# A change to a kernel

A Trainium2 kernel in raw Bass. Each change is traced through the code before it is run; then its result is given, and at the end why.

## The inputs

From the reference program:

~~~python
D_MODEL = 1024
BATCH = 1
SEQ = 512
DEPTH = 2
CHUNK = 64
N_A_LAYERS = DEPTH // 2
N_B_LAYERS = DEPTH - N_A_LAYERS
A_HEADS = 8
A_DQK = D_MODEL // 16
A_DV = D_MODEL // 8
A_QK = A_HEADS * A_DQK
A_V = A_HEADS * A_DV
A_IN = 2 * A_QK + 2 * A_V + 2 * A_HEADS
B_HEADS = 16
B_DH = D_MODEL // B_HEADS
B_DIM = B_HEADS * B_DH
LEFT_CHUNKS = 8
BAND = (LEFT_CHUNKS + 1) * CHUNK
MAX_REL = 256
N_REL = 2 * MAX_REL + 1
D_FF = -(-8 * D_MODEL // (3 * 256)) * 256
EPS = 1e-6
NEG_INIT = -1e30
DEPTH_2 = 1
HEAD_DIM = 64
DA_HEADS = 4
DA_QK = DA_HEADS * 2 * HEAD_DIM
DA_V = DA_HEADS * 2 * HEAD_DIM
NA_HEADS = 8
NA_W = NA_HEADS * HEAD_DIM
GRID_W = 64
NA_ROWS = 8
NA_COLS = 16
Q_BLOCK = 128
D_FF_2 = int(math.ceil(8 * D_MODEL / 3 / 256) * 256)
IN_COLS = 2 * DA_QK + DA_V + 3 * NA_W + 2 * D_MODEL
NEG = -1e30
_drawn_inputs = setup_inputs
def setup_inputs(seed=0):
    out = dict(first_inputs(seed))
    for name, value in second_inputs(seed + 1).items():
        if name != "x":
            out[name + "_2"] = value
    return out
def setup_inputs(seed=0):
    import zlib
    import numpy as np
    out = dict(_drawn_inputs(seed))
    spreads = {}
    factors = {'b_rel_bias': 3.807,
     'kv_norm_g': 3.245,
     'lambda_q1_2': 8.0,
     'subln_w_2': 3.631,
     'rpb_2': 4.007,
     'post_mix_w_2': 3.373,
     'pre_ffn_w_2': 3.435,
     'post_ffn_w_2': 4.84}
    for name, (base, spread) in spreads.items():
        noise = np.random.default_rng([zlib.crc32(name.encode()), seed]).standard_normal(out[name].shape)
        drawn = base * np.exp(spread * noise) if base else spread * noise
        out[name] = __import__('jax').numpy.asarray(drawn.astype(out[name].dtype))
    for name, factor in factors.items():
        out[name] = (out[name] * factor).astype(out[name].dtype)
    return out
~~~

## The kernel

This version passes the check below. Parts that the changes do not touch are left out, as marked.

~~~python
import math
from contextlib import ExitStack
import concourse.bass as bass
from concourse import mybir
F32 = mybir.dt.float32
F32R = mybir.dt.float32r
ACT = mybir.ActivationFunctionType
ALU = mybir.AluOpType
P = 128
S = 512
D = 1024
DT = D // P
TT = S // P
EPS = 1e-6
CHUNK = 64
A_HEADS, A_DQK, A_DV = 8, 64, 128
B_HEADS, DH = 16, 64
# ... lines 18 to 21 left out
DA_HEADS = 4
# ... lines 23 to 26 left out
SCALE = DH ** -0.5
# ... lines 28 to 35 left out
FIRST_BLOCK, LAST_BLOCK = (0, 0, 1, 2), (2, 3, 4, 4)
# ... lines 37 to 39 left out
def plan():
# ... lines 41 to 44 left out
    for name in ("v0", "q0", "k0", "o0", "w1", "q1", "k1", "w2", "w3"):
# ... lines 46 to 48 left out
    for f in range(3):
# ... lines 50 to 67 left out
        for half, kt in enumerate(HALVES):
# ... lines 69 to 71 left out
            else:
                add(f"down{f}{half}", "rows", 6, kt=kt)
# ... lines 74 to 86 left out
PIECES = (((4, 4, 4), (4, 4, 4)), ((4, 4, 2), (2, 4, 4)))
def weights_of(stage, i=0):
    if stage.kind == "rows":
# ... lines 90 to 95 left out
class Stream:
# ... lines 97 to 110 left out
    def part(self, step, i, of):
        if step >= len(self.steps):
            return []
        mine = self.steps[step]
        return mine[len(mine) * i // of:len(mine) * (i + 1) // of]
    def gates(self, step, blocks):
        both = [blocks[b] for b in self.out[step] if blocks[b].kind in ("gate", "wide") and b == blocks[b].b0 + blocks[b].blocks - 1]
        return [int(s.name[3]) for s in both]
    def step_of(self, b):
        return next((s for s, e in enumerate(self.ended) if b in e), -1)
    def splits(self, step):
        last = self.first + len(self.blocks)
        ended = [self.first - 1] if step == -1 else self.ended[step] if step < len(self.ended) else []
        found = [b + 2 for b in ended if b + 2 <= last]
        if self.own:
            found = [c for b in found for c in ({last - 1: [b, last], last: [last + 1]}.get(b, [b]))]
        return found
A_PAIRS, A_PHASES = A_HEADS // 2, 6
A_RATE = [6, 7, 7, 7, 7, 9] * 4 + [10, 10]
B_STEPS = 4 * B_HEADS // 2
B_RATE = [8] * 6 + [6] * 12 + [5] * 14 + [9] * 2
# ... lines 132 to 143 stand in the diff
    return u >= DA_STEPS and (width(u) <= 2 * P or u >= DA_STEPS + TT)
def turn_place(a, n, together=True):
    if a == 0 or not together:
        return 6, 0
    return (6, n * P) if n <= 2 else (7, 0)
def build(nc, x, a_w_in, a_b_gate, a_g_head, a_w_out, b_w_q, b_rel_bias, b_w_o, kv_norm_g, w_kv,
# ... lines 150 to 157 left out
    with ExitStack() as ctx:
        def sem(name):
            return ctx.enter_context(nc.semaphore(name))
        def sb(name, shape, dt=F32):
# ... lines 162 to 184 left out
        def at(name, kb, shape, dt=F32):
            return nc.alloc_sbuf_tensor_at(name, shape, dt, offset=region_base + int(kb * KB))
        work = at("work", 64, [P, 4, S])
# ... lines 188 to 203 left out
        lrow = at("lrow", 75, [1, 4, DH])
# ... lines 205 to 262 left out
        rpt = at("rpt", 72, [P, 2, 2, 5, P])
# ... lines 264 to 278 left out
        psum = ctx.enter_context(nc.psum_tensor("psum", [P, 8, S], F32))
# ... lines 280 to 320 left out
        s_done, s_biased, s_exp, s_inv, s_prob = (sem(n) for n in ("s_done", "s_biased", "s_exp", "s_inv", "s_prob"))
        t_done, t_out, pv_done, y_hi, y_lo = (sem(n) for n in ("t_done", "t_out", "pv_done", "y_hi", "y_lo"))
# ... lines 323 to 338 left out
        c_stream = Stream(st, c_names, C_RATE)
# ... lines 340 to 346 left out
        def split_places(m):
            c, w = m // 2 % 2, m % 2
            t = slice(2 * c + 4 * w, 2 * c + 4 * w + 2)
            if m >= 4:
                return qkt[c], qkb[:, t, :], qkd[:, :, :] if m == 6 else qka[:, t, :]
            low = qkb[:, 2 + 4 * w:4 + 4 * w, :] if c == 0 else qkc[:, 2 * w:2 * w + 2, :]
            return qkt[int(m == 1)], qka[:, t, :], low
# ... lines 354 to 359 stand in the diff
        HALF = [slice(0, S // 2), slice(S // 2, S)]
        cout, up20 = st["C_out"].b0, st["up20"].b0
        OUT_W = [(wh[:, 0], wl[:, 0]), (w1h, w1l), (wh[:, 1], wl[:, 1]), (w3h, w3l)]
        OUT_ORDER = (0, 1, 2, 3, 0, 2, 1, 3)
        def part_bank(name, i):
            return 4 + 2 * ((i + (name == "A_outB")) % 2)
        def half_count(name, i):
# ... lines 367 to 377 left out
        def run_pairs(eng, stage_, step, start):
            n = stage_.blocks // 2 - 1
            if n - start > 1:
                with eng.Fori(start, n) as j:
                    step(j, 0)
                    step(j, 1)
            else:
                for j in range(start, n):
                    step(j, 0)
                    step(j, 1)
        @block.sync
        def _(sp):
            def sources(name, i):
# ... lines 391 to 399 left out
                if s.kind == "rows":
# ... lines 401 to 423 left out
                elif name[:2] == "A_":
# ... lines 425 to 445 left out
            def load_neighbour_bias(p):
# ... lines 447 to 449 left out
                else:
                    sp.wait_ge(s_biased, C_SCORE0 + 2 * (DA_STEPS + 4 * (p - 1)))
                for a in range(2):
                    for r in range(NA_ROWS):
                        src = bass.AP(rp_dram.tensor, ((2 * p + a) * 15 + r) * 16,
                                      [[5 * NA_HEADS * 240, 16], [NA_HEADS * 240, 5], [1, P]])
                        sp.dma_start(rpt[16 * r:16 * r + 16, p % 2, a], src).then_inc(rpt_in[p % 2], 16)
# ... lines 457 to 465 left out
            def load_b_stream():
                p = 2
                for m, (s, i) in enumerate(b_stream.blocks):
# ... lines 469 to 475 left out
            def load_c_stream():
# ... lines 477 to 479 left out
                for s, i in c_stream.blocks:
                    while p < NA_HEADS // 2 and c_stream.step_of(s.b0 + i - 4) + 2 >= DA_STEPS + 4 * (p - 1):
# ... lines 482 to 526 left out
            for row, v in vectors[1:]:
                n = v.shape[0] // P
                sp.dma_start(gload[row:row + n, :], v.rearrange("(a b) -> a b", b=P)).then_inc(gain_in, 16)
# ... lines 530 to 595 left out
        def _(act):
# ... lines 597 to 605 left out
            def outputs(name, b, i, par):
# ... lines 607 to 609 left out
                for a in range(2 if two else 1):
# ... lines 611 to 623 left out
                    nc.scalar.activation(work[:, buf:buf + 1, :], tile, ACT.Square).then_inc(tile_sq, 1)
# ... lines 625 to 627 left out
            def epilogue(name, b, i, par):
                s = st[name]
                if s.kind == "up":
                    t = s.h0 + i
                    act.wait_ge(h_in, t + 1)
                    nc.scalar.activation(work[:, 1, :], work[:, 0, :], ACT.Sigmoid).then_inc(h_sig, 1)
                    act.wait_ge(h_full, t + 1)
                    nc.scalar.copy(hidh[:, bass.ds(i, 1), :], work[:, 2 + par:3 + par, :]).then_inc(h_hi, 1)
                elif s.squares:
                    outputs(name, b, i, par)
            def merge_epilogue(j, par):
                act.wait_ge(m_in, j + 1)
                nc.scalar.activation(work[:, 2 * par, :], work[:, 2 * par, :], ACT.Sigmoid,
                                     bias=gains[:, bass.ds(j + BGATE2 + DT, 1)]).then_inc(m_sig, 1)
                nc.scalar.activation(za[:, bass.ds(j, 1), :], za[:, bass.ds(j, 1), :], ACT.Sigmoid,
                                     bias=gains[:, bass.ds(j + BGATE2, 1)]).then_inc(m_sig, 1)
                act.wait_ge(m_sum, j + 1)
                nc.scalar.copy(mgh[:, bass.ds(j, 1), :], work[:, 2 * par + 1:2 * par + 2, :]).then_inc(m_hi, 1)
# ... lines 646 to 649 left out
            def linear(name, norm=None, begun=False, between=None):
                s = st[name]
                def step(j, par):
# ... lines 653 to 689 left out
            def out_and_up(name, up, root_of):
# ... lines 691 to 707 left out
                nc.scalar.activation(rs[:, :], psum[:, 4, :], ACT.Ln, bias=eps[:, 0:1]).then_inc(norm_root, 1)
# ... lines 709 to 725 left out
            def gate_logarithm(c, b):
# ... lines 727 to 735 left out
                nc.scalar.activation(tmp, tmp, ACT.Ln, bias=1.0).then_inc(o_step, 1)
            def attention_a():
# ... lines 738 to 751 left out
                nc.scalar.activation(lf[:, :], lf[:, :], ACT.Ln, bias=1.0).then_inc(g_act, 1)
# ... lines 753 to 762 left out
                for s in range(len(A_RATE)):
# ... lines 764 to 766 left out
                    if j == 0 and p >= 1:
                        act.wait_ge(a_ss, p)
                        nc.scalar.activation(hss[:, :], hss[:, :], ACT.Ln, bias=eps[:, 1:2]).then_inc(a_ln, 1)
# ... lines 770 to 773 left out
                        for i in range(2 * TT):
                            nc.scalar.activation(hq[:, i, :], og[:, 2 * p - 2 + i // TT, i % TT, :], ACT.Exp,
                                                 bias=hss[:, i:i + 1]).then_inc(a_f, 1)
                    if j == 0 and p < A_PAIRS:
                        if p >= 1:
                            act.wait_ge(a_pv, p)
                        for t in range(TT):
                            for a in range(2):
                                e = 2 * p + a
                                act.wait_ge(a_gm, e + 1)
                                nc.scalar.activation(pt[:, a, t, 0:S - t * P], psum[:, 6 + a, t * P:S], ACT.Exp,
                                                     bias=ut[:, t, e:e + 1], scale=-1.0).then_inc(a_d, 1)
# ... lines 786 to 802 left out
            def attention_b():
# ... lines 804 to 813 left out
                for s in range(B_STEPS + 2):
                    if s < B_STEPS:
                        n = (s % TT + 1) * P
                        for a in range(2):
                            g = 2 * s + a
                            row = work[:, g % 4, 0:n]
# ... lines 820 to 823 left out
                    if 0 <= u < B_STEPS:
                        p, qt = divmod(u, TT)
# ... lines 826 to 835 left out
            def rows_out(g, k0, k1, qt, together):
                n, q = k1 - k0, slice(qt * P, (qt + 1) * P)
                if together and n <= 2:
                    act.wait_ge(t_done, g + 2)
                    nc.scalar.copy(bpt[:, :, k0:k1, q],
                                   psum[:, 6, 0:2 * n * P].rearrange("p (a k q) -> p a k q", a=2, q=P)).then_inc(t_out, 2)
                    return
                for a in range(2):
                    act.wait_ge(t_done, g + a + 1)
                    nc.scalar.copy(bpt[:, a, k0:k1, q],
                                   psum[:, turn_place(a, n, together)[0], 0:n * P].rearrange("p (k q) -> p k q", q=P)
                                   ).then_inc(t_out, 1)
            def root(k):
                act.wait_ge(norm_sum, k)
                nc.scalar.activation(rs[:, :], psum[:, 4, :], ACT.Sqrt, bias=eps[:, 0:1]).then_inc(norm_root, 1)
# ... lines 851 to 871 left out
            def rows(name):
                s = st[name]
                merges = merges_before(s, 0)
                for i in range(s.blocks):
# ... lines 876 to 880 left out
                    if name == "down21" and i % 3 == 2:
                        c = i // 3
                        for t in range(TT):
# ... lines 884 to 886 left out
                            nc.scalar.activation(work[:, t, :], acc[:, t, c * S:(c + 1) * S], ACT.Square,
                                                 accum_out=rowsq[:, c, t:t + 1]).then_inc(row_sq, 1)
                            if c:
                                act.wait_ge(row_bias, 1)
                                act.wait_ge(row_sq, TT + t + 1)
                                nc.scalar.activation(rowrs[:, 1, t:t + 1], rowsq[:, 1, t:t + 1], ACT.Ln,
                                                     scale=1.0 / D, bias=rowrs[:, 0, t:t + 1]).then_inc(row_ln, 1)
# ... lines 894 to 901 left out
            def mixer_out():
                merges = merges_before(st["C_out"], 0)
                def halves(h):
# ... lines 905 to 908 left out
                    for a in range(2):
# ... lines 910 to 918 left out
                        nc.scalar.activation(work[:, q % 4, 0:S // 2], src, ACT.Square).then_inc(cs_sq, 1)
                def mixer_root(h):
                    act.wait_ge(pm_sum, h + 1)
                    nc.scalar.activation(rsm[:, HALF[h]], psum[:, 4 + h, HALF[h]], ACT.Ln, bias=eps[:, 0:1]
# ... lines 923 to 925 left out
                def ffn_root(h):
                    act.wait_ge(xp_sum, h + 1)
                    nc.scalar.activation(rs[:, HALF[h]], psum[:, 6 + h, HALF[h]], ACT.Ln, bias=eps[:, 0:1]
# ... lines 929 to 931 left out
                def tiles(h, t0, t1):
                    for t in range(t0, t1):
# ... lines 934 to 939 left out
                        nc.scalar.activation(work[:, t % 4, S // 2:S], res[:, t, HALF[h]], ACT.Square).then_inc(xp_sq, 1)
# ... lines 941 to 974 left out
            def attention_c():
# ... lines 976 to 983 left out
                nc.scalar.activation(work[:, 0, :], work[:, 0, :], ACT.Sqrt, bias=eps[:, 0:1]).then_inc(fin_root, 1)
# ... lines 985 to 990 left out
                for b in c_stream.splits(-1):
                    split_of(b)
                for s in range(C_STEPS + 2):
                    if s < C_STEPS:
                        for a in range(2):
                            g = C_SCORE0 + 2 * s + a
                            row = work[:, g % 4, 0:width(s)]
                            act.wait_ge(s_biased, g + 1)
                            nc.scalar.activation(row, row, ACT.Exp, bias=rowmax[:, g:g + 1], scale=-1.0,
                                                 accum_out=rowsum[:, g:g + 1]).then_inc(s_exp, 1)
                    n, part = divmod(s, TT)
                    head = n - 1
                    if 0 <= head < DA_HEADS and part == 2:
                        act.wait_ge(d_ss, head + 1)
                        nc.scalar.activation(ss[:, :], psum[:, 6, :], ACT.Ln, bias=eps[:, 1:2]).then_inc(d_ln, 1)
                        act.wait_ge(d_ln, head + 1)
                        nc.scalar.activation(ss[:, :], ss[:, :], ACT.Exp, scale=-0.5).then_inc(d_rs, 1)
                    if 0 <= head < DA_HEADS and part == 3:
                        act.wait_ge(d_full, head + 1)
                        nc.scalar.copy(yah[:, head, :], yaw[:, head, :]).then_inc(y_hi, 1)
                    u = s - 1
                    if 0 <= u < C_STEPS:
                        qt = u % TT
                        if qt == 0 and u:
                            act.wait_ge(pv_done, C_HEAD0 + u // TT)
                        if u < DA_STEPS:
                            act.wait_ge(t_done, c_turns(u) + 1)
                            nc.scalar.copy(bpt[:, 0, :, qt * P:(qt + 1) * P],
# ... lines 1019 to 1026 stand in the diff
                            act.wait_ge(d_sq, head + 1)
                            nc.scalar.copy(ssh[:, :], ss[:, :]).then_inc(sum_hi, 1)
                        else:
                            nc.scalar.copy(natural(ybh[:, head - DA_HEADS, :]),
                                           by_block(psum[:, 7, :], True)).then_inc(y_hi, 1)
                    for b in c_stream.splits(s):
                        split_of(b)
                    for b in c_stream.ended[s - 1] if s else ():
# ... lines 1035 to 1046 left out
            def first_part(k0, k1, signal):
                nc.scalar.copy(wvh[:, k0:k1, :], wv[:, k0:k1, :]).then_inc(signal, 1)
            def first_queries(k0, k1, signal):
                nc.scalar.copy(wh[:, 1, k0 * 256:k1 * 256], stage[:, 1, k0 * 256:k1 * 256]).then_inc(signal, 1)
# ... lines 1051 to 1084 left out
            nc.scalar.activation(rst[:, :, 0:1], xsq[:, :].unsqueeze(2), ACT.Sqrt, bias=eps[:, 0:1]).then_inc(x_root, 1)
# ... lines 1086 to 1093 left out
        def _(dve):
# ... lines 1095 to 1099 left out
            def add_square(event, t, buf):
# ... lines 1101 to 1104 left out
                vec.tensor_tensor(ss[:, :], ss[:, :], work[:, buf, :], ALU.add).then_inc(ss_added, 1)
# ... lines 1106 to 1111 left out
            def outputs(name, i, par, two):
                for a in range(2 if two else 1):
# ... lines 1114 to 1123 left out
                    if name == "down11":
                        dve.wait_ge(tile_sq2, t + 1)
                        dve.wait_ge(ss2_added, t + 1)
                        vec.tensor_tensor(ss2[:, :], ss2[:, :], work[:, 2 + par, :], ALU.add).then_inc(ss2_added, 1)
            def epilogue(name, b, i, par, between=None):
# ... lines 1129 to 1139 left out
                elif name[:3] in ("C_q", "C_k"):
# ... lines 1141 to 1144 left out
                    if m >= 6:
                        dve.wait_ge(pv_done, C_HEAD0 + DA_HEADS)
# ... lines 1147 to 1153 left out
                elif name[:3] == "C_v":
# ... lines 1155 to 1185 left out
                elif s.kind == "up":
                    t = s.h0 + i
                    vec.tensor_tensor(work[:, 0, :], ps[:, 0, :], rs[:, :], ALU.mult).then_inc(h_in, 1)
                    vec.tensor_tensor(work[:, 2 + par, :], ps[:, 1, :], rs[:, :], ALU.mult).then_inc(block_out, 1)
# ... lines 1190 to 1192 left out
                    vec.tensor_tensor(work[:, 0, :], work[:, 0, :], work[:, 1, :], ALU.mult).then_inc(h_act, 1)
                    dve.wait_ge(h_act, t + 1)
                    vec.tensor_tensor(work[:, 2 + par, :], work[:, 0, :], work[:, 2 + par, :], ALU.mult).then_inc(h_full, 1)
# ... lines 1196 to 1242 left out
            def mixer_out():
                def halves(h):
                    part = ss[:, HALF[h // 4]]
                    for q in (2 * h, 2 * h + 1):
# ... lines 1247 to 1251 left out
                        vec.tensor_tensor(part, part, work[:, q % 4, 0:S // 2], ALU.add).then_inc(cs_add, 1)
# ... lines 1253 to 1265 left out
                def add_square_of(h, t):
                    y, part = 8 * h + t, ssx[:, HALF[h]]
# ... lines 1268 to 1272 left out
                    vec.tensor_tensor(part, part, work[:, t % 4, S // 2:S], ALU.add).then_inc(xp_add, 1)
# ... lines 1274 to 1306 left out
            def linear(name, norm=None, begun=False):
                s = st[name]
                def step(j, par):
# ... lines 1310 to 1371 left out
            def attention_a():
# ... lines 1373 to 1422 left out
                for s in range(len(A_RATE) + 1):
# ... lines 1424 to 1433 left out
                    def probabilities(t):
                        for a in range(2):
# ... lines 1436 to 1439 left out
                            row = pt[:, a, t, 0:n]
# ... lines 1441 to 1474 left out
            def attention_b():
# ... lines 1476 to 1484 left out
                for s in range(B_STEPS + 3):
                    p, qt = divmod(s, TT)
                    n = (qt + 1) * P
                    if s < B_STEPS:
                        if qt == 0:
                            dve.wait_ge(relb_ready, p + 1)
                        for a in range(2):
                            g = 2 * s + a
                            dve.wait_ge(s_done, g + 1)
# ... lines 1494 to 1507 left out
                    if s < B_STEPS:
# ... lines 1509 to 1512 left out
                        for a in range(2):
                            row = work[:, (g + a) % 4, 0:n]
                            vec.tensor_scalar(row, row, rowinv[:, g + a:g + a + 1], None, ALU.mult).then_inc(s_prob, 1)
# ... lines 1516 to 1530 left out
            def feed_forward(f):
# ... lines 1532 to 1536 left out
                if f == 2:
                    rows("down20")
                    linear("up21")
                    rows("down21")
# ... lines 1541 to 1546 left out
            def rows(name):
# ... lines 1548 to 1553 left out
                def to_output(t):
# ... lines 1555 to 1561 left out
                    for c in (slice(0, S), slice(S, D)) if t == TT - 1 else (slice(0, D),):
                        vec.scalar_tensor_tensor(out=result[:, t, c], in0=acc[:, t, c], scalar=rowrs[:, 1, t:t + 1],
                                                 in1=result[:, t, c], op0=ALU.mult, op1=ALU.add).then_inc(ot_out, 1)
                for i in range(s.blocks):
# ... lines 1566 to 1568 left out
                    elif s.next:
# ... lines 1570 to 1593 left out
            def both_norms(between):
                norm_scale(4)
                w = work[:, 0, :]
# ... lines 1597 to 1613 left out
            def attention_c():
# ... lines 1615 to 1630 left out
                for s in range(C_STEPS + 3):
                    n, qt = divmod(s, TT)
                    head = n - 1
                    if s < C_STEPS:
                        if s < DA_STEPS:
                            dve.wait_ge(absd_scaled, n + 1)
                        elif qt == 0:
# ... lines 1638 to 1649 stand in the diff
                            dve.wait_ge(s_done, g + 1)
                            if s >= 2:
                                dve.wait_ge(t_done, turned)
                            vec.tensor_tensor_reduce(row, scores, bias, -SCALE, 3e38, ALU.add, ALU.min,
                                                     rowmax[:, g:g + 1]).then_inc(s_biased, 1)
                        if s < DA_STEPS - 1 and qt == TT - 1:
                            dve.wait_ge(s_biased, C_SCORE0 + 2 * (s + 1))
                            vec.tensor_scalar(absd[:, :], absd[:, :], 0.25, None, ALU.mult).then_inc(absd_scaled, 1)
                    if qt == 3 and 0 <= head < DA_HEADS:
                        dve.wait_ge(d_rs, head + 1)
                        vec.scalar_tensor_tensor(out=yaw[:, head, :], in0=psum[:, 7, :],
                                                 scalar=gains[:, SUBLN:SUBLN + 1], in1=ss[:, :],
                                                 op0=ALU.mult, op1=ALU.mult).then_inc(d_full, 1)
                    if qt == 0 and 1 <= head <= DA_HEADS:
# ... lines 1664 to 1670 stand in the diff
                                          ALU.subtract).then_inc(y_lo, 1)
                    for b in c_stream.ended[s - 2] if s >= 2 else ():
                        if b in C_QK:
                            score_lo(C_QK.index(b))
                    if 1 <= s <= len(c_stream.ended):
                        for b in c_stream.ended[s - 1]:
                            epilogue_of(b)
                    for b in c_stream.splits(s - 1):
                        split_of(b)
                    if s == DA_STEPS + 2:
                        dve.wait_ge(pv_done, C_HEAD0 + DA_HEADS)
                        vec.memset(bpt[:, :, 1, 3 * P:4 * P], 0.0).then_inc(pt_zero, 1)
                    if s < C_STEPS:
                        g, i = C_SCORE0 + 2 * s, c_inverses(s)
                        rows = [work[:, (g + a) % 4, 0:width(s)] for a in range(2)]
# ... lines 1686 to 1688 left out
                        if s < DA_STEPS:
                            vec.tensor_scalar(rowinv[:, g + 1:g + 2], rowinv[:, g + 1:g + 2], lam[:, 5:6], None,
                                              ALU.mult).then_inc(s_inv, 1)
                            vec.tensor_scalar(rows[0], rows[0], rowinv[:, g:g + 1], None, ALU.mult).then_inc(s_inv, 1)
                            dve.wait_ge(s_inv, i + 3)
                            vec.scalar_tensor_tensor(out=rows[0], in0=rows[1], scalar=rowinv[:, g + 1:g + 2],
                                                     in1=rows[0], op0=ALU.mult, op1=ALU.add).then_inc(s_prob, 1)
                        else:
                            for a in range(2):
                                vec.tensor_scalar(rows[a], rows[a], rowinv[:, g + a:g + a + 1], None,
                                                  ALU.mult).then_inc(s_prob, 1)
                    if C_STEPS - DT <= s < C_STEPS:
                        final_residual(s - C_STEPS + DT)
                    if qt == 1 and 0 <= head < DA_HEADS:
                        dve.wait_ge(sum_hi, len(sums_hi) + head + 1)
# ... lines 1704 to 1719 left out
            def first_low(k0, k1, event, count, signal):
                dve.wait_ge(event, count)
                vec.tensor_tensor(wvl[:, k0:k1, :], wv[:, k0:k1, :], wvh[:, k0:k1, :].bitcast(F32),
                                  ALU.subtract).then_inc(signal, 1)
            def first_queries(k0, k1, event, count, signal):
                c = slice(k0 * 256, k1 * 256)
# ... lines 1726 to 1771 left out
        def _(pe):
            mm = nc.tensor.matmul
            def three(out, a_hi, a_lo, b_hi, b_lo, start, stop):
                mm(out, a_hi, b_lo, start=start, stop=False)
                mm(out, a_lo, b_hi, start=False, stop=False)
                return mm(out, a_hi, b_hi, start=False, stop=stop)
# ... lines 1778 to 1880 left out
            def units_of(stream, step, i, of):
                for s, j, u in stream.part(step, i, of):
                    unit(s, j, u)
            def attention_a():
# ... lines 1885 to 1931 left out
                for t in range(TT):
                    last = mm(psum[:, 4, t * P:(t + 1) * P], ones[:, :], dg[:, t, :], start=True, stop=True)
# ... lines 1934 to 1940 left out
                mm(psum[:, 5, 0:1], ones[0:1, :], lam[0:1, 4:5], start=True, stop=True).then_inc(lam_mm, 1)
# ... lines 1942 to 1950 left out
                for s in range(len(A_RATE)):
                    p, j = divmod(s, A_PHASES)
                    def scores(t):
                        g, n = 8 * p + 2 * t, S - t * P
                        c = 2 * P if t == 3 else 0
                        for a in range(2):
                            rows = slice(A_DQK * a, A_DQK * a + A_DQK)
                            mm(psum[:, 4 + a, c:c + n], qk[rows, 4 + p, t * P:(t + 1) * P], qk[rows, p, t * P:S],
                               start=True, stop=True).then_inc(a_s, 1)
                    if p < A_PAIRS:
                        if j == 0:
# ... lines 1962 to 1966 left out
                            for a in range(2):
                                mm(psum[:, 6 + a, :], selr[:, 2 * p + a, :], gmx[:, :], start=True, stop=True
                                   ).then_inc(a_gm, 1)
                        if j == 2:
# ... lines 1971 to 1974 left out
                            scores(0)
                        if j == 3:
                            pe.wait_ge(a_p, 8 * p + 2)
                            scores(1)
                        if j == 4:
                            pe.wait_ge(a_p, 8 * p + 4)
                            scores(2)
                            scores(3)
                        if j == 5:
                            pe.wait_ge(a_p, 8 * p + 8)
                            pe.wait_ge(block_out, st[f"A_w{p}"].b0 + 2 if p else st["A_v0"].b0 + 1)
                            for a in range(2):
                                for i in range(TT):
                                    c = (A_DV + 1) * (i % 2)
                                    for t in range(i + 1):
                                        last = mm(psum[:, 4 + 2 * a + i // 2, c:c + A_DV + 1],
# ... lines 1991 to 2000 left out
                    units_of(a_stream, s, 0, 1)
            def attention_b():
# ... lines 2003 to 2007 left out
                units_of(b_stream, 0, 0, 2)
                for s in range(B_STEPS + 2):
                    p, qt = divmod(s, TT)
                    if s < B_STEPS:
                        n = (qt + 1) * P
                        if qt == 0 and p % 2 == 0:
                            pe.wait_ge(block_out, st[f"B_q{p // 2}"].b0 + 1)
                        pe.wait_ge(s_biased, 2 * s)
                        for a in range(2):
                            rows = slice(DH * a, DH * a + DH)
                            mm(psum[:, 4 + a, 0:n], bq[rows, p % 4, qt * P:(qt + 1) * P], bk[rows, p, 0:n],
                               start=True, stop=True).then_inc(s_done, 1)
                    if qt == 1 and p >= 1:
# ... lines 2021 to 2024 left out
                        for k in range(TT):
                            for a in range(2):
                                last = mm(psum[DH * a:DH * a + DH, 7, k * P:S], bv[:, p - 1, k, DH * a:DH * a + DH],
                                          bpt[:, a, k, k * P:S], start=(k == 0), stop=(k == TT - 1))
                        last.then_inc(pv_done, 1)
                    if s:
                        units_of(b_stream, s, 0, 2)
# ... lines 2032 to 2034 left out
                    if 0 <= u < B_STEPS:
# ... lines 2036 to 2039 left out
                        for a in range(2):
                            g = 2 * u + a
                            pe.wait_ge(s_prob, g + 1)
                            bank, c = turn_place(a, n)
                            for k in range(n):
                                last = nc.tensor.transpose(psum[:, bank, c + k * P:c + (k + 1) * P],
# ... lines 2046 to 2051 stand in the diff
                norm_total(4)
                multiply("C_ka0", first + 1, 1, False)
                multiply("C_va0", first + 2, 0, False, 6)
                turn_rs(2)
                pe.wait_ge(rst_ready, 3)
# ... lines 2057 to 2078 stand in the diff
                            pe.wait_ge(block_out, st[f"C_va{head // 2}"].b0 + 1)
                        else:
                            pe.wait_ge(v_in, 512 * ((head - DA_HEADS) // 2 + 1))
                        if head < DA_HEADS:
                            for k in range(TT):
                                last = mm(psum[:, 7, :], cva[:, k, head * P:(head + 1) * P], bpt[:, 0, k, :],
                                          start=(k == 0), stop=(k == TT - 1))
                        else:
                            if head == DA_HEADS:
                                pe.wait_ge(pt_zero, 1)
                            for k, q0, q1 in ((1, 0, 4), (2, 1, 4), (0, 0, 2), (3, 2, 4)):
                                for a in range(2):
                                    c = (head - DA_HEADS) * P + DH * a
                                    last = mm(psum[DH * a:DH * a + DH, 7, q0 * P:q1 * P], cvb[:, k, c:c + DH],
                                              bpt[:, a, k, q0 * P:q1 * P], start=(k == 1), stop=(k == 3))
                        last.then_inc(pv_done, 1)
                    if 0 <= head < DA_HEADS and qt == 2:
                        pe.wait_ge(ones_ready, 1)
                        pe.wait_ge(sum_lo, len(sums_lo) + head + 1)
                        pe.wait_ge(t_out, c_turns(s - 1))
                        mm(psum[:, 6, :], ones_r[:, :], ssl[:, :], start=True, stop=False)
                        mm(psum[:, 6, :], ones_r[:, :], ssh[:, :], start=False, stop=True).then_inc(d_ss, 1)
                    u = s - 1
                    summing = 0 <= head < DA_HEADS and qt == 2
                    together = u < C_STEPS and turns_together(u)
                    of = 2 if together else 4 if summing and u >= DA_STEPS else 3
                    units_of(c_stream, s, 0, of)
                    if summing:
                        units_of(c_stream, s, 1, of)
                    for a in range(2):
                        if 0 <= u < C_STEPS and (a == 0 or u >= DA_STEPS):
                            i = c_turns(u) + a
                            nk = width(u) // P
                            pe.wait_ge(s_prob, i + 1)
                            if a == 0 or not together:
                                pe.wait_ge(t_out, i)
                            if a and together and nk == 3:
                                pe.wait_ge(y_lo, C_HEAD0 + u // TT)
                            if a == 0 and summing:
                                pe.wait_ge(d_ln, head + 1)
                            row = work[:, (C_SCORE0 + 2 * u + a) % 4, :]
                            bank, c = turn_place(a, nk, together)
                            for k in range(nk):
                                last = nc.tensor.transpose(psum[:, bank, c + k * P:c + (k + 1) * P],
                                                           row[:, k * P:(k + 1) * P], ident[:, :])
                            last.then_inc(t_done, 1)
                        if not together and (a or of != 3 or not summing):
                            units_of(c_stream, s, a + of - 2, of)
                    if together:
                        units_of(c_stream, s, 1, of)
                merge(st["C_merge"].b0, 0, True)
                merge(st["C_merge"].b0 + 1, 1)
                with nc.tensor.Fori(1, st["C_merge"].blocks // 2) as j:
                    merge(st["C_merge"].b0 + 2 * j, 0)
                    merge(st["C_merge"].b0 + 2 * j + 1, 1)
            def merge(b, par, first=False):
                pe.wait_ge(w_lo, b + 1)
                pe.wait_ge(block_out, b - 1)
                k = 0
                for bank, inh, inl, kt in ((0, xh, xl, DT), (1, yah, yal, 4), (2, ybh, ybl, 4)):
                    if first and bank == 2:
                        pe.wait_ge(block_out, b)
                        pe.wait_ge(y_lo, C_HEAD0 + DA_HEADS + NA_HEADS // 2)
# ... lines 2142 to 2196 left out
            def linear(name, norm=None):
# ... lines 2198 to 2205 left out
                elif s.blocks > 4:
# ... lines 2207 to 2209 left out
            def norm_total(k):
                pe.wait_ge(ones_ready, 1)
                for i, bank in ((4, 5), (3, 4)) if k == 4 else ((k - 1, 4),):
                    pe.wait_ge(sum_lo, i + 1)
                    mm(psum[:, bank, :], ones_r[:, :], sums_lo[i][:, :], start=True, stop=False)
                    last = mm(psum[:, bank, :], ones_r[:, :], sums_hi[i][:, :], start=False, stop=True)
                last.then_inc(norm_sum, 1)
            def mixer_out():
# ... lines 2218 to 2234 left out
                for h in range(8):
# ... lines 2236 to 2253 left out
                    if h == 4:
                        half_product(4, 1, range(4))
                        pe.wait_ge(cs_add, 8)
                        mm(psum[:, 4, HALF[0]], ones[:, :], ss[:, HALF[0]], start=True, stop=True).then_inc(pm_sum, 1)
                    half_product(h, 1, range(4 if h == 4 else 0, DT)).then_inc(cs_done if h < 4 else mm_done, 1)
                for b in range(2):
# ... lines 2260 to 2262 left out
                    if b == 0:
                        half_up(0, 0, 1, range(3))
                        pe.wait_ge(cs_add, 16)
                        mm(psum[:, 5, HALF[1]], ones[:, :], ss[:, HALF[1]], start=True, stop=True).then_inc(pm_sum, 1)
                    else:
                        pe.wait_ge(xp_add, 8)
                        mm(psum[:, 6, HALF[0]], ones[:, :], ssx[:, HALF[0]], start=True, stop=True).then_inc(xp_sum, 1)
# ... lines 2270 to 2276 left out
                mm(psum[:, 7, HALF[1]], ones[:, :], ssx[:, HALF[1]], start=True, stop=True).then_inc(xp_sum, 1)
# ... lines 2278 to 2313 left out
            def rows(name):
                s, half = st[name], int(name[5])
                sem_, count = ready(name)
                for i in range(s.blocks):
                    c, m = divmod(i, 3)
                    par, bank, k0, kn = (s.b0 + i) % 2, TT * ((half + c) % 2), sum(PIECES[half][c][:m]), PIECES[half][c][m]
# ... lines 2320 to 2325 left out
                    if m < 2:
                        for kk in range(kn):
                            if c == 0:
                                pe.wait_ge(sem_, count + k0 + kk + 1)
# ... lines 2330 to 2406 left out
~~~

## The check

Each version is built for the chip and then run in the instruction-level simulator with its race detector on. The run must end, and the outputs must be finite and agree with the reference within bounds. A version can fail by a data race, a semaphore race, a deadlock, NaN or inf, wrong values, a read of memory that it has not written, or a refusal by the build. The simulator fills memory that was never written with NaN and refuses most reads of bytes that still belong to an earlier tile. The race detector takes semaphore waits and drains, with what follows from them, as order. Queue order serves between TensorE's matmuls and transposes, except in the row-tile case below; on another engine it does not order a compute instruction's write after an earlier compute instruction's read, whatever the distance. It also counts as data races, when nothing orders them, two engines on one PSUM bank and 32-partition quadrant, reads included; two matmuls from different row tiles of one tiling mode into one bank and quadrant; and two Pool instructions in which different Q7 cores both read or both write the same 16 partitions, the cores being counted from each operand's start partition. A wait on an engine's compute instruction covers its earlier compute instructions. Most reads of SBUF or PSUM bytes last written under another tensor's name are refused, padding included.

## Change 1, to the kernel above

~~~diff
--- before.py
+++ after.py
@@ -132,12 +132,14 @@
 C_STEPS, DA_STEPS = 4 * (DA_HEADS + NA_HEADS // 2), 4 * DA_HEADS
 C_RATE = [6] * 24 + [7] * 8 + [4] * 2
 C_SCORE0, C_TURN0, C_INV0, C_HEAD0 = 2 * B_STEPS, 2 * B_STEPS, B_STEPS, B_HEADS // 2
+def query_tile(step):
+    return step % TT if step < DA_STEPS else (0, 3, 1, 2)[step % TT]
 def c_turns(step):
     return C_TURN0 + step + max(0, step - DA_STEPS)
 def c_inverses(step):
     return C_INV0 + 3 * min(step, DA_STEPS) + max(0, step - DA_STEPS)
 def key_tiles(step):
-    return (0, TT) if step < DA_STEPS else (FIRST_BLOCK[step % TT], LAST_BLOCK[step % TT])
+    return (0, TT) if step < DA_STEPS else (FIRST_BLOCK[query_tile(step)], LAST_BLOCK[query_tile(step)])
 def width(step):
     return P * (key_tiles(step)[1] - key_tiles(step)[0])
 def turns_together(u):
@@ -354,6 +356,8 @@
         def head_places(n, w):
             hi, lo = split_places(4 * (n // DA_HEADS) + 2 * (n % 4 // 2) + w)[1:]
             return hi[:, n % 2], lo[:, n % 2]
+        def values_phase(head):
+            return 2 if DA_HEADS <= head < C_STEPS // TT - 1 else 1
         def roots(k):
             return k + (k + 1) // 2
         TURN_BANK = {1: 6, 2: 4}
@@ -1019,8 +1023,8 @@
                                            psum[:, 6, :].rearrange("p (k q) -> p k q", q=P)).then_inc(t_out, 1)
                         else:
                             k0, k1 = key_tiles(u)
-                            rows_out(c_turns(u), k0, k1, qt, turns_together(u))
-                    if part == 1 and head >= 0:
+                            rows_out(c_turns(u), k0, k1, query_tile(u), turns_together(u))
+                    if head >= 0 and part == values_phase(head):
                         act.wait_ge(pv_done, C_HEAD0 + head + 1)
                         if head < DA_HEADS:
                             nc.scalar.activation(ss[:, :], psum[:, 7, :], ACT.Square).then_inc(d_sq, 1)
@@ -1638,12 +1642,13 @@
                             dve.wait_ge(rpt_in[n % 2], 256 * ((n - DA_HEADS) // 2 + 1))
                         for a in range(2):
                             g = C_SCORE0 + 2 * s + a
-                            row, scores = work[:, g % 4, 0:width(s)], psum[:, 4 + a, 0:width(s)]
+                            c = 2 * P if s >= DA_STEPS and qt == 1 else 0
+                            row, scores = work[:, g % 4, 0:width(s)], psum[:, 4 + a, c:c + width(s)]
                             if s < DA_STEPS:
                                 bias = absd[:, 384 - qt * P:384 - qt * P + S]
                                 turned = c_turns(s - 1)
                             else:
-                                bias = rpt[:, n % 2, a, (slice(0, 4, 3), slice(1, 4), slice(1, 4), slice(1, 5, 3))[qt], :]
+                                bias = rpt[:, n % 2, a, (slice(0, 4, 3), slice(1, 4), slice(1, 4), slice(1, 5, 3))[query_tile(s)], :]
                                 row = row.rearrange("p (a b) -> p a b", b=P)
                                 scores = scores.rearrange("p (a b) -> p a b", b=P)
                                 turned = min(c_turns(s - 2) + a + 1, c_turns(s - 1))
@@ -1664,7 +1669,7 @@
                         dve.wait_ge(y_hi, C_HEAD0 + head)
                         vec.tensor_tensor(yal[:, head - 1, :], yaw[:, head - 1, :],
                                           yah[:, head - 1, :].bitcast(F32), ALU.subtract).then_inc(y_lo, 1)
-                    if qt == 2 and head >= DA_HEADS:
+                    if head >= DA_HEADS and qt == values_phase(head) + 1:
                         dve.wait_ge(y_hi, C_HEAD0 + head + 1)
                         vec.tensor_tensor(natural(ybl[:, head - DA_HEADS, :]), by_block(psum[:, 7, :], True),
                                           natural(ybh[:, head - DA_HEADS, :].bitcast(F32)),
@@ -2046,6 +2051,17 @@
                                                            work[:, g % 4, k * P:(k + 1) * P], ident[:, :])
                             last.then_inc(t_done, 1)
                     units_of(b_stream, s, 1, 2)
+            def c_scores(s, c):
+                n, tile, (k0, k1) = s // TT, query_tile(s), key_tiles(s)
+                query, key = slice(tile * P, (tile + 1) * P), slice(k0 * P, k1 * P)
+                (q_h, q_l), (k_h, k_l) = head_places(n, 0), head_places(n, 1)
+                for i, (q, k) in enumerate(((q_l, k_h), (q_h, k_l), (q_h, k_h))):
+                    for a in range(2):
+                        rows = slice(DH * a, DH * a + DH)
+                        last = mm(psum[:, 4 + a, c:c + width(s)], q[rows, query], k[rows, key],
+                                  start=(i == 0), stop=(i == 2))
+                        if i == 2:
+                            last.then_inc(s_done, 1)
             def attention_c():
                 first = st["C_qa0"].b0
                 multiply("C_qa0", first, 0, True)
@@ -2057,22 +2073,15 @@
                 for s in range(C_STEPS + 2):
                     n, qt = divmod(s, TT)
                     head = n - 1
-                    if s < C_STEPS:
+                    if s < C_STEPS and (s < DA_STEPS or qt != 1):
                         if qt == 0 and n % 2 == 0:
                             pe.wait_ge(c_lo, n + 2)
                         if s:
                             pe.wait_ge(s_biased, C_SCORE0 + 2 * s)
-                        k0, k1 = key_tiles(s)
-                        query, key = slice(qt * P, (qt + 1) * P), slice(k0 * P, k1 * P)
-                        (q_h, q_l), (k_h, k_l) = head_places(n, 0), head_places(n, 1)
-                        for i, (q, k) in enumerate(((q_l, k_h), (q_h, k_l), (q_h, k_h))):
-                            for a in range(2):
-                                rows = slice(DH * a, DH * a + DH)
-                                last = mm(psum[:, 4 + a, 0:width(s)], q[rows, query], k[rows, key],
-                                          start=(i == 0), stop=(i == 2))
-                                if i == 2:
-                                    last.then_inc(s_done, 1)
-                    if head >= 0 and qt == 1:
+                        c_scores(s, 0)
+                        if s >= DA_STEPS and qt == 0:
+                            c_scores(s + 1, 2 * P)
+                    if head >= 0 and qt == values_phase(head):
                         pe.wait_ge(t_out, c_turns(TT * n))
                         pe.wait_ge(y_lo, C_HEAD0 + head)
                         if head < DA_HEADS:
~~~

### Trace

1. Hunks in the diff's order.
 - `query_tile`: from step `DA_STEPS` = 16 on, phases 0 to 3 take query tiles 0, 3, 1, 2. `key_tiles`, and through it `width`, follow.
 - `values_phase(head)`: 2 for heads 4 to 6, 1 otherwise (`C_STEPS // TT - 1` = 7).
 - ACT: `rows_out` takes `query_tile(u)` for the `bpt` columns, and the copy out of bank 7 moves to `values_phase(head)`.
 - DVE bias: at phase 1 of the later steps it reads `psum[:, 4 + a, 256:512]`; `rpt` is indexed by `query_tile(s)`.
 - DVE `y_lo`: moves to `values_phase(head) + 1`.
 - PE: a new `c_scores(s, c)`; phase 0 of the later steps issues it for `s` at column 0 and for `s + 1` at column 256, and phase 1 issues none. The value product moves to `values_phase(head)`. Banks 4 and 5 and semaphores `s_done` and `s_biased` are involved.

2. Are the new widths and columns legal? From `FIRST_BLOCK` (0, 0, 1, 2) and `LAST_BLOCK` (2, 3, 4, 4), tile 0 has 2 key blocks, tile 3 has 2, tile 1 has 3 and tile 2 has 3. Phases 0 to 3 therefore have widths 256, 256, 384, 384. Steps 16 and 17 fill columns 0:256 and 256:512 of a 512-column bank exactly. The rpt slices, `slice(0, 4, 3)` for tile 0 and `slice(1, 5, 3)` for tile 3, both give two blocks, and tiles 1 and 2 give three. Shapes agree.

3. Does the second group's `start=True` destroy the first group's scores in the same bank? The Trainium skill's PSUM page states that `first_mm` clears the has_written bits of the whole 2 KiB bank over the written quadrants, but not the data. Step 16's group has ended (`stop=(i == 2)`) before step 17's first matmul is issued, and TensorE matmuls complete in order. No matmul adds to columns 0:256 afterwards, so the values stay.

4. Are `s_done` counts consistent? At step 16, `C_SCORE0` = 2 * 32 = 64 and g = 64 + 32 = 96. `c_scores(16, 0)` raises `s_done` to 97 (a = 0, bank 4), then 98 (a = 1, bank 5). `c_scores(17, 256)` raises it to 99 and 100. DVE at step 16 waits for 97 and 98, and at step 17 for 99 and 100. The counts match. Phase 2, s = 18, waits `s_biased` ≥ 64 + 36 = 100, which covers both preceding steps.

5. Who may touch bank 4 at the moment DVE reads it for step 16? On PE, the order is:
 - `pe.wait_ge(s_biased, 96)`.
 - Three pairs of matmuls of `c_scores(16, 0)`: bank 4, bank 5, bank 4, bank 5, bank 4 (`s_done` = 97), bank 5 (`s_done` = 98).
 - At once `c_scores(17, 2 * P)`: bank 4, bank 5, three times, columns 256:512. `c_scores` contains no wait, and none stands between the two calls.

 On DVE, for a = 0 the order is `dve.wait_ge(s_done, 97)`, then `dve.wait_ge(t_done, turned)`, then `vec.tensor_tensor_reduce(row, scores, bias, ...)`, with `scores` in bank 4, columns 0:256. The increment to 97 comes from the fifth matmul of the first call. The first matmul of the second call, `psum[:, 4, 256:512]`, is the seventh. The wait on 97 covers the fifth and earlier, not the seventh.

6. Does the `t_done` wait close this? For s = 16, `turned` is `min(c_turns(14) + a + 1, c_turns(15))`, with `C_TURN0` = 64: the minimum of 79 + a and 79, which is 79. It is the turn of step 14, issued in PE's loop trip 15, ahead of all the scores in trip 16. For s = 20 and a = 0: `c_turns(18)` = 64 + 18 + 2 = 84, so 85 against `c_turns(19)` = 86; the turn of step 18 is issued in trip 19, before trip 20's scores. In every trip this wait names a turn that precedes both score calls, so it says nothing of the second call.

7. Can another edge make PE hold the second call until DVE has read? It would have to be a PE wait between step 16's scores and the second call, such as one on `s_biased` 97 or more. None stands there: the first wait on `s_biased` after step 16's scores is at s = 18, after the second call. The removed phase-1 trip carried `pe.wait_ge(s_biased, C_SCORE0 + 2 * s)` for s = 17, which was 98: exactly the wait that kept step 17's matmuls behind DVE's reads of step 16. It went with the merge. The printed lines from the DVE's `rpt_in` wait to the reduce are complete, so no hidden wait sits there.

8. Do disjoint columns excuse it? The output has 128 query rows, so all four quadrants are written, and DVE reads all 128 partitions. The PSUM page of the Trainium skill says a different address in the same bank and quadrant still collides, and that such access must be guarded by bank and quadrant. The check counts two engines on one bank and quadrant as a data race. Bank 5 has the same exposure: DVE waits 98 for a = 1, and PE's eighth matmul writes bank 5 next. The pattern recurs at steps 20, 24 and 28.

9. Could the delayed value product deadlock? ACT at s = 4n + 1 waits `pv_done` ≥ `C_HEAD0 + n`, now met in PE trip 4n + 2. For n = 5, s = 21: ACT has already issued its exponentials for step 21. PE in trip 21 needs `s_prob` of step 20 and `t_out` of the turns before it, both from earlier trips. Trip 22 needs `s_biased` of step 21, which DVE gives early in its trip. The product then waits `t_out` ≥ `c_turns(20)`, given in ACT's trip 20, and releases ACT. No cycle shows among the printed waits; `unit`'s own waits are left out and cannot be judged.

10. Is bank 7 safe? At u = 4n + 2 with width 384 and `together`, the second turn uses bank 7 in PE trip 4n + 3 and waits `y_lo` ≥ `C_HEAD0 + n`. DVE gives that at phase 3, after ACT's copy at phase 2. For head 7 the phase is 1: PE at s = 33, DVE at s = 34, both inside their ranges. The zeroed block `bpt[:, :, 1, 3 * P:4 * P]` is still untouched by tile 3's rows, which are k = 2 and 3.

11. Weighing. Arithmetic, counts, bank 7 and the tail hold together. The fault is in step 5: TensorE writes columns 256:512 of banks 4 and 5 for step s + 1 while VectorE, released by step s's count, reads columns 0:256 of the same banks, with no wait between them. It is unordered on every schedule and first met at step 16. The forecast is a data race of the PSUM bank kind.

Verdict before the run: it fails with a data race (chance of passing: 4 in 100).

### Result

The version failed with a data race.

~~~text
PsumBankConflict: PSUM bank conflict (core 0): DVE READ(psum) and the earlier PE WRITE(psum) both use PSUM bank 4, partitions 0-31, and nothing orders them: the earlier instruction is PE instruction #6269 and engine DVE is only synchronized with PE instructions through #6263.
Prior Instruction I-11338 :  PE Matmult out=[dt.float32@psum_set+2304:[[4096, 128], [1, 256]]] in=[dt.float32r@qkb_115_set+2304:[[4096, 64], [1, 256]], dt.float32r@qkb_115_set+384:[[4096, 64], [1, 128]]] start_tensor_calc=False stop_tensor_calc=True tile_size=(64, 128) tile_position=(0, 0)  update:S[s_done]++1
Current Instruction I-5378 : DVE TENSOR_TENSOR_REDUCE_ADD_MIN wait:S[t_done]>=79 out=[dt.float32@work_49_set:[[2048, 128], [1, 256]], dt.float32@rowmax_set+96:[[128, 128], [1, 1]]] in=[dt.float32@psum_set+2048:[[4096, 128], [1, 256]], dt.float32@rpt_131_set:[[2560, 128], [384, 2], [1, 128]], 300000000000000000000000000000000000000, -0.125] isa_opcode=175 verify=True op_name=TENSOR_TENSOR_REDUCE_ADD_MIN rd1_en=True subdim=0 shape=CustomDveShape.STT imm2=0.0 row=2 perf_max=0 stateful=False 
~~~

## Trying a fix

Step 5 found it: #6269, the last bank 4 matmul of `c_scores(17, 2 * P)` (offset 2304 is 2048 + 256), lies six past #6263, which `s_done` 97 covers. DVE needs 99 before reading bank 4 and 100 before bank 5, hence `g + 3` at every later phase 0.

~~~diff
--- before.py
+++ after.py
@@ -1653,5 +1653,5 @@
                                 scores = scores.rearrange("p (a b) -> p a b", b=P)
                                 turned = min(c_turns(s - 2) + a + 1, c_turns(s - 1))
-                            dve.wait_ge(s_done, g + 1)
+                            dve.wait_ge(s_done, g + (3 if s >= DA_STEPS and qt == 0 else 1))
                             if s >= 2:
                                 dve.wait_ge(t_done, turned)
~~~

The counts 99 and 100 cover both calls' writes to banks 4 and 5, and step 18's scores wait for `s_biased` 100, after both DVE reads. No PE wait stands between the calls, so the larger counts bring no cycle there. Steps 20, 24 and 28 follow alike. The remaining risk is the delayed value product against left-out waits or buffer reuse; the printed waits show neither a cycle nor a race. Chance of passing: 88 in 100.

The patched version stopped with an error in the simulator.

~~~text
RuntimeError: I-11438: start=False matmul into psum outside an open accumulation group in that PSUM bank (none started, already stopped, or the data belongs to another group): missing start=True?
~~~

### A second try, on top of the first

The bank conflict no longer shows; another fault that it hid does. The message names a `start=False` matmul outside an open group. The change makes `width(17)` 2 * P, where the old tile order gave 3 * P, so `turns_together(17)` turns true. PE's trip 18 has u = 17, head 3 and qt 2, so `together` and `summing` both hold for the only time, and `of` is 2. `if summing:` issues `units_of(c_stream, s, 1, 2)`, and the closing `if together:` issues the same part again. I-11438 is likely one of those repeated matmuls; `unit` is left out. Each part must go out once. Dropping the summing copy keeps half of the units ahead of the turns, where `of = 4` put parts 0 and 1.

~~~diff
--- before.py
+++ after.py
@@ -2113,5 +2113,5 @@
                     of = 2 if together else 4 if summing and u >= DA_STEPS else 3
                     units_of(c_stream, s, 0, of)
-                    if summing:
+                    if summing and not together:
                         units_of(c_stream, s, 1, of)
                     for a in range(2):
~~~

Trip 18 now issues part 0, both turns and part 1, each once; the summing trips 6, 10 and 14 are not together and keep their parts. Bank 6 stays guarded: the sum waits for `t_out` 82, and the first turn waits for `d_ln`. The second half of the units now follows both turns, so a left-out wait could still bite, as could the later value products, which have not been shown to run cleanly. Chance of passing: 84 in 100.

The patched version passed the check.

The pass confirms both patches together; the patched version was not run on a chip. The merged score calls and later value products stay, so the patch cures both faults. Half of the units still stand between head 3's sum and step 17's turns in trip 18, as in the passing kernel; the quarter that stood there between the two turns now follows both. That I-11438 is a repeated unit matmul rests on the left-out `unit`, as the try says, though the pass fits it. The printed lines show no other place to mend.

## Why change 1 failed

The rule for the race is in the check and on the Trainium skill's PSUM page: two engines may not share one bank and quadrant without order, even at disjoint columns. In the passing kernel the phase-1 wait on `s_biased` held the next scores behind both reads. A chip could be harmed wherever the write and the read overlap in time: the PSUM page says a TensorE write against a VectorE read there raises `PSUM_COLLISION`, and colliding reads mostly return wrong data.

The second fault has its own rule, which the simulator's message points to: in the simulator a matmul with `start=False`, issued as the units' matmuls are here, needs an open accumulation group. A part of the units that begins inside a group can therefore not be issued again after the group has stopped. On a chip, by the PSUM page, such a matmul adds again wherever the written-bit is set, and no error is raised. Before the change, step 17's third key block kept `turns_together(17)` false, and the summing trip split its units in four.

The trace in hindsight. The forecast was right for the version as it was run. Step 5 decided it, with steps 6 and 7 ruling out other order. Step 8's bank 5 exposure is the same fault, and the patched version's `g + 3`, which is 100 for a = 1, closes it as well.

The weighing in step 11 overlooked a second fault, which the first one hid. Step 2 worked out the new widths, but the trace did not carry them into `together` and `of` at trip 18, where head 3's sum falls together with a turn of width 256. Step 9 rested partly on left-out lines, the waits of `unit`. The patched version ran through the trips of steps 9 and 10 and showed neither a deadlock nor a bank 7 fault.

To carry over. When two score groups go into one PSUM bank and quadrant, check that the reader on another engine waits for the second group's last matmul in that bank, or that the second group waits for the reader, since disjoint columns do not separate engines. When trips are merged, list the waits that the dropped trip carried. When steps are reordered, follow the new widths into every predicate computed from them, and count that each part of the work is still issued once.
